# A change to a kernel

A Trainium2 kernel in Tile. Each change is traced through the code before it is run; then its result is given, and at the end why.

## The inputs

From the reference program:

~~~python
D_MODEL = 1024
BATCH = 1
SEQ = 512
DEPTH = 2
N_A = DEPTH // 2
N_B = DEPTH - N_A
GLA_HEADS = 4
GLA_QK = D_MODEL // 2
GLA_V = D_MODEL
GLA_HEAD_K = GLA_QK // GLA_HEADS
GLA_HEAD_V = GLA_V // GLA_HEADS
GATE_RANK = 16
GATE_TAU = 16.0
GLA_CHUNK = 64
GLA_IN = 2 * GLA_QK + 2 * GLA_V + GATE_RANK
SB_HEADS = 16
SB_HEAD_DIM = D_MODEL // SB_HEADS
BLOCK_Q = 128
D_FF = 4 * D_MODEL
DEEPNORM_ALPHA = (2.0 * DEPTH) ** 0.25
DEEPNORM_BETA = (8.0 * DEPTH) ** -0.25
LN_EPS = 1e-5
RMS_EPS = 1e-6
kernel_name = "yoco_gla_stickbreaking_deepnorm"
_drawn_inputs = setup_inputs
def setup_inputs(seed: int = 0) -> dict:
    key = jax.random.key(seed)
    ks = jax.random.split(key, 16)
    nrm = lambda k, shape, s: jax.random.normal(k, shape, jnp.float32) * s
    return {
        "x": nrm(ks[0], (BATCH, SEQ, D_MODEL), 1.0),
        "gla_w_in": nrm(ks[1], (N_A, D_MODEL, GLA_IN), D_MODEL ** -0.5),
        "gla_w_a2": nrm(ks[2], (N_A, GATE_RANK, GLA_QK), GATE_RANK ** -0.5),
        "gla_b_a": nrm(ks[3], (N_A, GLA_QK), 0.1),
        "gla_norm_g": 1.0 + nrm(ks[4], (N_A, GLA_HEAD_V), 0.02),
        "gla_w_o": nrm(ks[5], (N_A, GLA_V, D_MODEL), GLA_V ** -0.5 * DEEPNORM_BETA),
        "kv_w": nrm(ks[6], (D_MODEL, 2 * D_MODEL), D_MODEL ** -0.5),
        "sb_w_q": nrm(ks[7], (N_B, D_MODEL, D_MODEL), D_MODEL ** -0.5),
        "sb_w_o": nrm(ks[8], (N_B, D_MODEL, D_MODEL), D_MODEL ** -0.5 * DEEPNORM_BETA),
        "mlp_w_up": nrm(ks[9], (DEPTH, D_MODEL, D_FF), D_MODEL ** -0.5),
        "mlp_w_down": nrm(ks[10], (DEPTH, D_FF, D_MODEL), D_FF ** -0.5 * DEEPNORM_BETA),
        "ln_g": 1.0 + nrm(ks[11], (DEPTH, 2, D_MODEL), 0.02),
        "ln_b": nrm(ks[12], (DEPTH, 2, D_MODEL), 0.02),
    }
def setup_inputs(seed=0):
    import zlib
    import numpy as np
    out = dict(_drawn_inputs(seed))
    spreads = {}
    factors = {'gla_b_a': 6.289, 'gla_norm_g': 8.0}
    for name, (base, spread) in spreads.items():
        noise = np.random.default_rng([zlib.crc32(name.encode()), seed]).standard_normal(out[name].shape)
        drawn = base * np.exp(spread * noise) if base else spread * noise
        out[name] = __import__('jax').numpy.asarray(drawn.astype(out[name].dtype))
    for name, factor in factors.items():
        out[name] = (out[name] * factor).astype(out[name].dtype)
    return out
~~~

## The kernel

This version passes the check below.

~~~python
import math
from contextlib import ExitStack
import concourse.bass as bass
import concourse.tile as tile
from concourse import mybir
from concourse._compat import with_exitstack
F32 = mybir.dt.float32
F32R = mybir.dt.float32r
I32 = mybir.dt.int32
AF = mybir.ActivationFunctionType
ALU = mybir.AluOpType
P = 128
S = 512
D = 1024
NT = S // P
NK = D // P
DFF = 4096
QK = 512
HV = 256
GH = 4
RANK = 16
CH = 64
SBH = 16
DH = 64
ALPHA = 4.0 ** 0.25
LN_EPS = 1e-5
RMS_EPS = 1e-6
ZCAP = 40.0
@with_exitstack
def yoco_kernel(ctx: ExitStack, tc: tile.TileContext, x, gla_w_in, gla_w_a2, gla_b_a, gla_norm_g,
                gla_w_o, kv_w, sb_w_q, sb_w_o, mlp_w_up, mlp_w_down, ln_g, ln_b, out):
    nc = tc.nc
    x2 = x[0]
    out2 = out[0]
    w_in = gla_w_in[0]
    const = ctx.enter_context(tc.tile_pool(name="const", bufs=1))
    big = ctx.enter_context(tc.tile_pool(name="big", bufs=1))
    wts = ctx.enter_context(tc.tile_pool(name="wts", bufs=1))
    psp = ctx.enter_context(tc.tile_pool(name="psp", bufs=8, space=bass.MemoryType.PSUM))
    uid = [0]
    def nm(s):
        uid[0] += 1
        return f"{s}{uid[0]}"
    def bank():
        return psp.tile([P, 512], F32, tag="b", name=nm("ps"))
    def row_tile():
        return big.tile([P, D], F32, tag="h", bufs=4, name=nm("h"))
    def unit(dtype):
        return big.tile([P, 4, 512], dtype, tag="T", bufs=8, name=nm("T"))
    def split_piece(src, a):
        raw = wts.tile([P, 1024], F32, tag="raw", bufs=3, name=nm("raw"))
        nc.sync.dma_start(out=raw.rearrange("p (a b) -> p a b", a=a), in_=src)
        return split_tile(raw, a)
    def split_tile(raw, a):
        v = lambda w: w.rearrange("p (a b) -> p a b", a=a)
        hi = wts.tile([P, 1024], F32R, tag="hi", bufs=6, name=nm("hi"))
        nc.scalar.activation(hi, raw, AF.Copy)
        lo = wts.tile([P, 1024], F32R, tag="lo", bufs=6, name=nm("lo"))
        nc.vector.tensor_tensor(lo, raw, hi.bitcast(F32), op=ALU.subtract)
        return v(hi), v(lo)
    def block(w, r0, c0):
        return w[r0:r0 + 256, c0:c0 + 512].rearrange("(a p) c -> p a c", p=P)
    def pieces_512(w, r0, nkt, c0):
        got = []
        for kp in range(nkt // 2):
            hi, lo = split_piece(block(w, r0 + 256 * kp, c0), 2)
            got += [(hi[:, 0, :], lo[:, 0, :]), (hi[:, 1, :], lo[:, 1, :])]
        return got
    def piece_128(w, c0):
        hi, lo = split_piece(w[:, c0:c0 + 128].rearrange("(a p) c -> p a c", p=P), 8)
        return [(hi[:, k, :], lo[:, k, :]) for k in range(8)]
    def mm3(ps, a, b, first, last):
        nc.tensor.matmul(ps, lhsT=a[0], rhs=b[0], start=first, stop=False)
        nc.tensor.matmul(ps, lhsT=a[0], rhs=b[1], start=False, stop=False)
        nc.tensor.matmul(ps, lhsT=a[1], rhs=b[0], start=False, stop=last)
    def put(hi, lo, ps, keep=lambda ins: ins):
        keep(nc.scalar.activation(hi, ps, AF.Copy))
        keep(nc.vector.tensor_tensor(lo, ps, hi.bitcast(F32), op=ALU.subtract))
    class Split:
        def __init__(self, n=2):
            self.hi, self.lo = [], []
            for _ in range(n):
                self.grow()
        def grow(self):
            self.hi.append(unit(F32R))
            self.lo.append(unit(F32R))
        def k(self, kt, c0=0, cn=512):
            u, i = divmod(kt, 4)
            return self.hi[u][:, i, c0:c0 + cn], self.lo[u][:, i, c0:c0 + cn]
    def transpose_into(sp, u, t, src, **how):
        ps = bank()
        for i in range(4):
            nc.tensor.transpose(out=ps[:, 128 * i:128 * i + 128], in_=src[:, 128 * i:128 * i + 128], identity=ident)
        c = slice(128 * t, 128 * t + 128)
        put(sp.hi[u][:, :, c], sp.lo[u][:, :, c], ps.rearrange("p (a b) -> p a b", a=4), **how)
    nc.scalar.preload_act_table_set("natural_log_exp_and_others")
    def tri(pool, name, dtype, val, fill, pattern, op, mult, base=0):
        t = pool.tile([P, P], dtype, name=name)
        nc.gpsimd.memset(t, val)
        nc.gpsimd.affine_select(out=t, in_=t, pattern=pattern, compare_op=op, fill=fill, base=base,
                                channel_multiplier=mult)
        return t
    ident = tri(const, "ident", F32, 0.0, 1.0, [[-1, P]], ALU.not_equal, 1)
    mhalf = const.tile([P, GH * NT], F32, name="mhalf")
    nc.gpsimd.memset(mhalf, -0.5)
    def lnvec(l, i):
        g = const.tile([P, D], F32, tag="lng", name=nm("lng"))
        b = const.tile([P, D], F32, tag="lnb", name=nm("lnb"))
        nc.sync.dma_start(out=g, in_=ln_g[l, i].partition_broadcast(P))
        nc.sync.dma_start(out=b, in_=ln_b[l, i].partition_broadcast(P))
        return g, b
    def lncols(l, i):
        g = const.tile([P, NK], F32, tag="gcol", name=nm("gcol"))
        b = const.tile([P, NK], F32, tag="bcol", name=nm("bcol"))
        nc.sync.dma_start(out=g, in_=ln_g[l, i].rearrange("(k p) -> p k", p=P))
        nc.sync.dma_start(out=b, in_=ln_b[l, i].rearrange("(k p) -> p k", p=P))
        return g, b
    def small(n, tag):
        return const.tile([P, n], F32, tag=tag, bufs=2, name=nm(tag))
    class Rows:
        def __init__(self):
            self.h = row_tile()
            self.st = self.less = None
        def add(self, n, ps, first, last=False, op=ALU.add):
            h = self.h[:, 512 * n:512 * n + 512]
            if first:
                nc.vector.scalar_tensor_tensor(h, h, ALPHA, ps, op0=ALU.mult, op1=op)
            else:
                nc.vector.tensor_tensor(h, h, ps, op=op)
            if last:
                self.stat(n, h)
        def stat(self, n, h):
            if self.st is None:
                self.st = const.tile([P, 2, 6], F32, tag="bst", bufs=5, name=nm("bst"))
            nc.vector.bn_stats(out=self.st[:, n, :], in_=h)
        def stats(self):
            mv = small(2, "mv")
            nc.vector.bn_aggr(out=mv, in_=self.st)
            self.st = None
            ve = small(1, "ve")
            nc.vector.tensor_scalar(ve, mv[:, 1:2], LN_EPS, None, op0=ALU.add)
            rs = small(1, "rs")
            nc.gpsimd.tensor_tensor(rs, ve, mhalf[:, 0:1], op=ALU.pow)
            self.mean, self.rs = mv[:, 0:1], rs
        def centre(self):
            nc.vector.tensor_scalar(self.h, self.h, self.mean, self.rs, op0=ALU.subtract, op1=ALU.mult)
        def affine(self, vec):
            for v, op in zip(vec, (ALU.mult, ALU.add)):
                for n in range(2):
                    c = slice(512 * n, 512 * n + 512)
                    nc.vector.tensor_tensor(self.h[:, c], self.h[:, c], v[:, c], op=op)
        def stats_apart(self, work):
            room = work()
            junk = room[:, 0:D]
            total, less, squares, ve, rs = (room[:, D + 8 * i:D + 8 * i + 1] for i in range(5))
            nc.scalar.activation(junk, self.h, AF.Copy, accum_out=total)
            nc.vector.tensor_scalar(less, total, -1.0 / D, None, op0=ALU.mult)
            nc.scalar.activation(junk, self.h, AF.Square, bias=less, accum_out=squares)
            nc.vector.tensor_scalar(ve, squares, 1.0 / D, LN_EPS, op0=ALU.mult, op1=ALU.add)
            nc.gpsimd.tensor_tensor(rs, ve, mhalf[:, 0:1], op=ALU.pow)
            self.less, self.rs = less, rs
        def norm(self, vec, done, pieces):
            g, b = vec
            h = self.h
            if self.less is not None:
                first = nc.vector.scalar_tensor_tensor(h, h, self.less, g, op0=ALU.add, op1=ALU.mult)
            else:
                first = nc.vector.scalar_tensor_tensor(h, h, self.mean, g, op0=ALU.subtract, op1=ALU.mult)
            tc.keep_in_program_order(first)
            for c in pieces:
                nc.vector.scalar_tensor_tensor(h[:, c], h[:, c], self.rs, b[:, c], op0=ALU.mult, op1=ALU.add)
                done(c)
    def turn_affine(sp, u, t, src, cols, y):
        g, b = cols
        ps = bank()
        for i in range(4):
            nc.tensor.transpose(out=ps[:, 128 * i:128 * i + 128], in_=src[:, 128 * i:128 * i + 128], identity=ident)
        for i in range(4):
            k, c = 4 * u + i, slice(128 * i, 128 * i + 128)
            nc.scalar.activation(y[:, c], ps[:, c], AF.Identity, bias=b[:, k:k + 1], scale=g[:, k:k + 1])
        c = slice(128 * t, 128 * t + 128)
        put(sp.hi[u][:, :, c], sp.lo[u][:, :, c], y.rearrange("p (a b) -> p a b", a=4))
    def by_tiles(mm):
        for t in range(NT):
            mm(t)
            yield t
            if t > 0:
                yield ~(t - 1)
    def finish(steps, cols, hs, sp, work):
        def turn(t, work):
            for u in range(2):
                turn_affine(sp, u, t, hs[t].h[:, 512 * u:512 * u + 512], cols, work())
        rest = list(range(NT))
        for t in steps:
            if t < 0:
                turn(~t, work)
                rest.remove(~t)
            else:
                hs[t].stats()
                hs[t].centre()
        return [lambda work, t=t: turn(t, work) for t in rest]
    def rows(sp, t, pcs, ks):
        ps = bank()
        for i, k in enumerate(ks):
            mm3(ps, sp.k(k, 128 * t, 128), pcs[i], i == 0, i == len(ks) - 1)
        return ps
    def cols(sp, pcs, mid=None):
        ps = bank()
        for k in range(8):
            if mid:
                mid(k)
            mm3(ps, pcs[k], sp.k(k), k == 0, k == 7)
        return ps
    K8 = range(8)
    A0, A1 = slice(0, 64), slice(64, P)
    def seven(a1, a2, weights, pool, hs, fresh, norms=(), mid=None, ends=False):
        tt = nc.vector.tensor_tensor
        lo_t, hi_t = slice(0, 256), slice(256, 512)
        a11, a21, a12, a22 = a1[:, :, lo_t], a1[:, :, hi_t], a2[:, :, lo_t], a2[:, :, hi_t]
        bs = []
        def more(b, h, k, j):
            nc.gpsimd.dma_start(out=b.rearrange("p (a b) -> p a b", a=2), in_=weights(k, h, j), accum_op=ALU.add)
        for h in range(2):
            four_b = []
            for k, j, other in ((1, 1, (0, 1)), (0, 1, (0, 0)), (0, 0, None), (1, 0, None)):
                b = pool.tile([P, 1024], F32, tag="B", bufs=8, name=nm("B"))
                nc.sync.dma_start(out=b.rearrange("p (a b) -> p a b", a=2), in_=weights(k, h, j))
                if other:
                    more(b, h, *other)
                four_b.append(b)
            bs.append(four_b)
        def split_a(a):
            u = unit(F32R)
            put(u[:, :, lo_t], u[:, :, hi_t], a)
            return lambda k, s: (u[:, k, 128 * s:128 * s + 128], u[:, k, 256 + 128 * s:384 + 128 * s])
        def split_b(i):
            got = []
            for h in range(2):
                hi, lo = split_tile(bs[h][i], 2)
                got += [(hi[:, 0, :], lo[:, 0, :]), (hi[:, 1, :], lo[:, 1, :])]
            return got
        def plain_b(k, j):
            got = []
            for h in range(2):
                hi, lo = split_piece(weights(k, h, j), 2)
                got += [(hi[:, 0, :], lo[:, 0, :]), (hi[:, 1, :], lo[:, 1, :])]
            return got
        seen = set()
        ys, xs, zs = ([None, None] for _ in range(3))
        def add(s, banks, i, j, last=False):
            hs[2 * i + s].add(j, banks[s], fresh and (i, j, s) not in seen, last and 2 * i + s in norms,
                              ALU.subtract if j else ALU.add)
            seen.add((i, j, s))
        def part(s, a, b, banks, opens, closes):
            if opens:
                banks[s] = bank()
            for k in range(4):
                for x, y in ((0, 0), (0, 1), (1, 0)):
                    nc.tensor.matmul(banks[s], lhsT=a(k, s)[x], rhs=b[k][y],
                                     start=opens and (k, x, y) == (0, 0, 0),
                                     stop=closes and (k, x, y) == (3, 1, 0), skip_group_check=True)
        def product(a, b, banks, opens, closes, i, j, last=False):
            for s in range(2):
                part(s, a, b, banks, opens, closes)
                add(s, banks, i, j, last)
        s1, s2 = (lambda u: (u[:, :, lo_t], u[:, :, hi_t]))(unit(F32))
        product(split_a(a11), split_b(2), ys, True, False, 0, 0)
        second = split_a(a12), split_b(3)
        if mid:
            mid()
        minus = lambda out, a, b: nc.vector.scalar_tensor_tensor(out, a, -1.0, b, op0=ALU.mult, op1=ALU.subtract)
        tt(s2, a11, a21, op=ALU.subtract)
        seventh = split_a(s2)
        tt(s1, a22, a21, op=ALU.subtract)
        third = split_a(s1), split_b(1)
        minus(s2, s1, a11)
        for h, (b22, b12, b11, b21) in enumerate(bs):
            if ends:
                more(b11, h, 0, 1)
                more(b11, h, 1, 1)
            else:
                tt(b11, b22, b11, op=ALU.add)
        product(*second, xs, True, True, 0, 0, last=True)
        fourth = split_a(s2), split_b(2)
        product(*third, zs, True, False, 1, 1)
        minus(a12, a12, s2)
        for h, (b22, b12, b11, b21) in enumerate(bs):
            if ends:
                for k, j in ((0, 0), (0, 1), (1, 1)):
                    more(b21, h, k, j)
            else:
                tt(b21, b21, b11, op=ALU.add)
        product(*fourth, ys, False, False, 0, 1)
        p3, p7 = (split_a(a12), plain_b(1, 1)), (seventh, split_b(0))
        p4 = split_a(a22), split_b(3)
        for s in range(2):
            part(s, *p3, zs, False, True)
            add(s, zs, 0, 1, last=True)
            yield s
        for s in range(2):
            part(s, *p7, ys, False, False)
            add(s, ys, 1, 1, last=True)
            yield ~s
        for s in range(2):
            part(s, *p4, ys, False, True)
            add(s, ys, 1, 0, last=True)
            yield 2 + s
    gl = tc.tile_pool(name="gla", bufs=1, reuse_waits="tile")
    glp = gl.__enter__()
    gp = tc.tile_pool(name="gate", bufs=1, reuse_waits="tile")
    amask = tri(glp, "amask", I32, 1, 0.0, [[1, P]], ALU.is_ge, -1)
    normg = glp.tile([P, HV], F32, name="normg")
    cs = glp.tile([P, GH, S], F32, name="cs")
    ss = glp.tile([P, GH, NT], F32, name="ss")
    rstd = glp.tile([P, GH, NT], F32, name="rstd")
    gtp = gp.__enter__()
    onerow = gtp.tile([CH, 1], F32, name="onerow")
    nc.gpsimd.memset(onerow, 0.0)
    nc.gpsimd.affine_select(out=onerow, in_=onerow, pattern=[[0, 1]], compare_op=ALU.not_equal, fill=1.0,
                            base=-RANK, channel_multiplier=1)
    def gate_weights():
        wa_raw = gtp.tile([P, 8, RANK], F32, name="wa_raw")
        nc.sync.dma_start(out=wa_raw, in_=w_in[:, 2 * QK + 2 * D:].rearrange("(a p) c -> p a c", p=P))
        wa = gtp.tile([P, 8, P], F32R, name="wa")
        nc.gpsimd.memset(wa.bitcast(F32), 0.0)
        nc.scalar.activation(wa[:, :, 0:RANK], wa_raw, AF.Copy)
        nc.vector.tensor_tensor(wa[:, :, 32:32 + RANK], wa_raw, wa[:, :, 0:RANK].bitcast(F32), op=ALU.subtract)
        a2 = gtp.tile([P, QK], F32, name="a2")
        nc.gpsimd.memset(a2, 0.0)
        for o in (0, CH):
            nc.sync.dma_start(out=a2[o:o + RANK, :], in_=gla_w_a2[0])
            nc.sync.dma_start(out=a2[o + RANK:o + RANK + 1, :], in_=gla_b_a[0:1, :])
            nc.sync.dma_start(out=a2[o + 32:o + 32 + RANK, :], in_=gla_w_a2[0])
        a2_hi = gtp.tile([P, QK], F32R, name="a2_hi")
        a2_lo = gtp.tile([P, QK], F32R, name="a2_lo")
        put(a2_hi, a2_lo, a2)
        nc.sync.dma_start(out=normg, in_=gla_norm_g[0].partition_broadcast(P))
        return wa, a2_hi, a2_lo
    xs, pss = [row_tile() for _ in range(NT)], [bank() for _ in range(NT)]
    pcs = []
    xT = Split()
    vT = [(unit(F32R), unit(F32R)) for _ in range(2)]
    warm = bank()
    for i in range(9):
        nc.tensor.transpose(out=warm[:, :P], in_=ident, identity=ident)
    todo = []
    for u in range(2):
        for t in range(NT):
            nc.sync.dma_start(out=xs[t][:, 512 * u:512 * u + 512],
                              in_=x2[128 * t:128 * t + 128, 512 * u:512 * u + 512])
            if t % 2 == 0:
                trio = [wts.tile([P, 1024], dt, tag=tag, bufs=n, name=nm(tag))
                        for tag, dt, n in (("raw", F32, 3), ("hi", F32R, 6), ("lo", F32R, 6))]
            raw, hi, lo = (w[:, 512 * (t % 2):512 * (t % 2) + 512] for w in trio)
            k = 4 * u + t
            nc.sync.dma_start(out=raw, in_=w_in[128 * k:128 * k + 128, 2 * QK:2 * QK + 512])
            transpose_into(xT, u, t, xs[t][:, 512 * u:512 * u + 512], keep=tc.keep_in_program_order)
            put(hi, lo, raw, keep=tc.keep_in_program_order)
            pcs.append((hi, lo))
            if k == 5:
                wa, a2_hi, a2_lo = gate_weights()
            todo.append([(t, q) for q in range(4 * u, k)] + [(j, k) for j in range(t + 1)])
            for i in range((10, 4)[k] if k < 2 else 0):
                nc.tensor.transpose(out=warm[:, :P], in_=ident, identity=ident)
            for j, kk in todo.pop(0) if len(todo) > 1 else ():
                mm3(pss[j], xT.k(kk, 128 * j, 128), pcs[kk], kk == 0, kk == 7)
    for j, kk in todo.pop():
        mm3(pss[j], xT.k(kk, 128 * j, 128), pcs[kk], kk == 0, kk == 7)
    for t in range(NT):
        put(vT[0][0][:, t, :], vT[0][1][:, t, :], pss[t])
    gmask = gtp.tile([P, S], F32, name="gmask")
    nc.gpsimd.memset(gmask, 1.0)
    nc.gpsimd.memset(gmask.rearrange("p (c i) -> p c i", i=CH)[:, :, 0:1], 0.0)
    ps = bank()
    for k in range(8):
        xh, xl = xT.k(k)
        nc.tensor.matmul(ps, lhsT=wa[:, k, :], rhs=xh, start=(k == 0), stop=False)
        nc.tensor.matmul(ps, lhsT=wa[:, k, :], rhs=xl, start=False, stop=(k == 7))
    a1 = gtp.tile([P, S], F32R, name="a1")
    nc.scalar.activation(a1[:CH, :], ps[:CH, :], AF.Identity, bias=onerow)
    nc.vector.scalar_tensor_tensor(a1[CH:, :], ps[:CH, :], onerow, a1[:CH, :].bitcast(F32), op0=ALU.add,
                                   op1=ALU.subtract)
    pcs = pieces_512(w_in, 0, 8, 2 * QK + 512)
    for h in range(GH):
        ps = rows(xT, h, pcs, K8)
        put(vT[1][0][:, h, :], vT[1][1][:, h, :], ps)
        ps = bank()
        c = slice(128 * h, 128 * h + 128)
        nc.tensor.matmul(ps, lhsT=a2_hi[:, c], rhs=a1, start=True, stop=False)
        nc.tensor.matmul(ps, lhsT=a2_lo[:, c], rhs=a1, start=False, stop=True)
        e = gtp.tile([P, S], F32, tag="e", bufs=3, name=nm("e"))
        nc.vector.tensor_scalar(e, ps, -1.0, ZCAP, op0=ALU.mult, op1=ALU.min)
        nc.scalar.activation(e, e, AF.Exp)
        nc.scalar.activation(e, e, AF.Ln, bias=1.0)
        nc.vector.scalar_tensor_tensor(e, ps, -1.0, e, op0=ALU.mult, op1=ALU.max)
        nc.vector.tensor_tensor_scan(cs[:, h, :], gmask, e, 0.0, op0=ALU.mult, op1=ALU.add)
    os_ = [row_tile() for _ in range(NT)]
    gp.__exit__(None, None, None)
    hp = tc.tile_pool(name="heads", bufs=1, reuse_waits="tile")
    hdp = hp.__enter__()
    def g2(dtype=F32):
        return hdp.tile([P, 512], dtype, tag="g2", bufs=16, name=nm("g"))
    def halves(src, n=512):
        hi, lo = g2(F32R), g2(F32R)
        put(hi[:, :n], lo[:, :n], src[:, :n])
        return hi, lo
    c4 = lambda a: a.rearrange("p (t c i) -> p t c i", c=2, i=CH)
    class Head:
        def __init__(self, h):
            self.h = h
        def decays(self):
            h = self.h
            b = cs[:, h, :]
            b3 = b.rearrange("p (c i) -> p c i", i=CH)
            last = b3[:, :, CH - 1:CH]
            self.e1, self.e2, self.e3 = g2(), g2(), g2()
            nc.vector.tensor_tensor(self.e3.rearrange("p (c i) -> p c i", i=CH), b3,
                                    last.broadcast_to([P, 8, CH]), op=ALU.subtract)
            nc.scalar.activation(self.e2, b, AF.Exp, scale=1.0 / 16.0)
            nc.scalar.activation(self.e3, self.e3, AF.Exp, scale=1.0 / 16.0)
            nc.scalar.activation(self.e1, b, AF.Exp, scale=-1.0 / 16.0)
            dec = hdp.tile([P, NT, 2], F32, tag="dec", bufs=2, name=nm("dec"))
            nc.scalar.activation(dec.rearrange("p a (b o) -> p (a b) o", o=1), last, AF.Exp, scale=-1.0 / 16.0)
            self.dec2 = hdp.tile([P, NT, 1], F32, tag="dec2", bufs=2, name=nm("dec2"))
            nc.vector.tensor_tensor(self.dec2, dec[:, :, 0:1], dec[:, :, 1:2], op=ALU.mult)
            self.fq = hdp.tile([P, NT, 2, 1], F32, tag="fq", bufs=2, name=nm("fq"))
            self.fk = hdp.tile([P, NT, 2, 1], F32, tag="fk", bufs=2, name=nm("fk"))
            nc.gpsimd.memset(self.fq, 1.0)
            nc.gpsimd.memset(self.fk, 1.0)
            nc.gpsimd.tensor_copy(out=self.fq[:, :, 1, :], in_=dec[:, :, 0:1])
            nc.gpsimd.tensor_copy(out=self.fk[:, :, 0, :], in_=dec[:, :, 1:2])
        def keys(self):
            ps = cols(xT, piece_128(w_in, QK + 128 * self.h))
            self.kd, self.ke, self.k2 = self.e2, self.e3, g2()
            nc.vector.tensor_tensor(self.ke, ps, self.e3, op=ALU.mult)
            nc.vector.tensor_tensor(self.kd, ps, self.e2, op=ALU.mult)
            nc.vector.tensor_tensor(c4(self.k2), c4(self.ke), self.fk.broadcast_to([P, NT, 2, CH]), op=ALU.mult)
        def queries(self):
            ps = cols(xT, piece_128(w_in, 128 * self.h))
            self.qd, self.q2 = self.e1, g2()
            nc.vector.scalar_tensor_tensor(self.qd, ps, 128.0 ** -0.5, self.e1, op0=ALU.mult, op1=ALU.mult)
            nc.vector.tensor_tensor(c4(self.q2), c4(self.qd), self.fq.broadcast_to([P, NT, 2, CH]), op=ALU.mult)
            self.q2 = halves(self.q2)
        def scores(self):
            kd, qd, ke = self.kd, self.qd, self.ke
            kps = bank()
            for t in range(NT - 1):
                c = slice(128 * t, 128 * t + 128)
                nc.tensor.transpose(out=kps[:, c], in_=self.k2[:, c], identity=ident)
            self.kr = halves(kps, 384)
            aps = bank()
            for t in range(NT):
                c = slice(128 * t, 128 * t + 128)
                early, later = slice(128 * t, 128 * t + CH), slice(128 * t + CH, 128 * t + 128)
                for rows_, w, a, b in ((A0, kd, early, early), (A1, kd, later, later), (A0, ke, early, later)):
                    nc.tensor.matmul(aps[rows_, b], lhsT=w[:, a], rhs=qd[:, b], start=True, stop=True)
            att = g2()
            nc.gpsimd.memset(att, 0.0)
            for rows_, b in ((A0, slice(0, P)), (A1, slice(CH, P))):
                v = lambda w: w[rows_, :].rearrange("p (t c) -> p t c", t=NT)[:, :, b]
                nc.vector.copy_predicated(v(att), amask[rows_, b].unsqueeze(1).broadcast_to([64, NT, b.stop - b.start]),
                                          v(aps))
            self.att = halves(att)
        def outputs(self):
            h = self.h
            vc = 256 * (h % 2)
            v = lambda t: tuple(w[:, t, vc:vc + HV] for w in vT[h // 2])
            part = lambda w, t: tuple(a[:, 128 * t:128 * t + 128] for a in w)
            sts, splits = [None], [None]
            for t in range(NT - 1):
                ups = bank()[:, :HV]
                mm3(ups, part(self.kr, t), v(t), True, True)
                st = hdp.tile([P, HV], F32, tag="state", bufs=4, name=nm("state"))
                if t == 0:
                    nc.vector.tensor_copy(out=st, in_=ups)
                else:
                    nc.vector.scalar_tensor_tensor(st, sts[t], self.dec2[:, t, :], ups, op0=ALU.mult, op1=ALU.add)
                sts.append(st)
                splits.append([hdp.tile([P, HV], F32R, tag="split", bufs=6, name=nm("split")) for _ in range(2)])
                put(*splits[-1], st)
            for t in range(NT):
                ops = bank()[:, :HV]
                mm3(ops, part(self.att, t), v(t), True, t == 0)
                if t > 0:
                    mm3(ops, part(self.q2, t), splits[t], False, True)
                junk = hdp.tile([P, HV], F32, tag="junk", bufs=2, name=nm("junk"))
                nc.scalar.activation(junk, ops, AF.Square, accum_out=ss[:, h, t:t + 1])
                nc.vector.tensor_tensor(os_[t][:, HV * h:HV * h + HV], ops, normg, op=ALU.mult)
            nc.vector.tensor_scalar(ss[:, h, :], ss[:, h, :], 1.0 / HV, RMS_EPS, op0=ALU.mult, op1=ALU.add)
            nc.gpsimd.tensor_tensor(rstd[:, h, :], ss[:, h, :], mhalf[:, :NT], op=ALU.pow)
    heads = [Head(h) for h in range(GH)]
    heads[0].decays()
    heads[0].keys()
    heads[0].queries()
    for h in range(1, GH):
        heads[h].decays()
        heads[h].keys()
        heads[h - 1].scores()
        heads[h].queries()
        heads[h - 1].outputs()
    onT = []
    def gate(t, n, pcs):
        ps = rows(xT, t, pcs, K8)
        sg = sgs()
        nc.scalar.activation(sg, ps, AF.Silu)
        for j in range(2):
            h = 2 * n + j
            c = slice(HV * h, HV * h + HV)
            nc.vector.scalar_tensor_tensor(os_[t][:, c], os_[t][:, c], rstd[:, h, t:t + 1],
                                           sg[:, HV * j:HV * j + HV], op0=ALU.mult, op1=ALU.mult)
    def turn_gated(t, n):
        ps = bank()
        for i in range(4):
            c = slice(128 * i, 128 * i + 128)
            nc.tensor.transpose(out=ps[:, c], in_=os_[t][:, 512 * n + 128 * i:512 * n + 128 * i + 128], identity=ident)
        nc.scalar.activation(onT[n][:, :, 128 * t:128 * t + 128], ps.rearrange("p (a b) -> p a b", a=4), AF.Copy)
    pcs = pieces_512(w_in, 0, 8, 2 * QK + D)
    heads[3].scores()
    sgs = g2
    gate(0, 0, pcs)
    heads[3].outputs()
    hp.__exit__(None, None, None)
    op = tc.tile_pool(name="gated", bufs=1, reuse_waits="tile")
    opp = op.__enter__()
    def sgs():
        return opp.tile([P, 512], F32, tag="sg", bufs=4, name=nm("sg"))
    onT.append(unit(F32))
    for t in (1, 2, 3):
        gate(t, 0, pcs)
        turn_gated(t - 1, 0)
    pcs = pieces_512(w_in, 0, 8, 2 * QK + D + 512)
    onT.append(unit(F32))
    gate(0, 1, pcs)
    turn_gated(3, 0)
    for t in (1, 2, 3):
        gate(t, 1, pcs)
        turn_gated(t - 1, 1)
    tc.keep_in_program_order(nc.scalar.preload_act_table_set("sigmoid_and_others"))
    hs = [Rows() for _ in range(NT)]
    for t in range(NT):
        nc.sync.dma_start(out=hs[t].h, in_=x2[128 * t:128 * t + 128, :])
    vec, vcols = lnvec(0, 0), lncols(0, 0)
    steps = seven(*onT, lambda k, h, j: block(gla_w_o[0], 512 * k + 256 * h, 512 * j), opp, hs, True, norms=range(NT),
                  mid=lambda: turn_gated(3, 1), ends=True)
    hT = Split()
    late = finish(steps, vcols, hs, hT, sgs)
    op.__exit__(None, None, None)
    gl.__exit__(None, None, None)
    NG = DFF // 512
    def mlp(l, hT, late, vec, done):
        ml = tc.tile_pool(name=nm("mlp"), bufs=1, reuse_waits="tile")
        mlp_ = ml.__enter__()
        def four():
            return mlp_.tile([P, 4, 512], F32, tag="s2", bufs=3, name=nm("s2"))
        def work(n=1):
            return four()[:, 0:n, :].rearrange("p a b -> p (a b)")
        def up(g):
            pcs = pieces_512(mlp_w_up[l], 0, 8, 512 * g)
            pss = [bank() for _ in range(4)]
            for c0, cn in ((0, 256), (256, 256)) if g == 0 else ((0, 512),):
                steps = [(k, f) for k in range(6) for f in range(4)] + [(k, f) for f in range(4) for k in (6, 7)]
                for k, f in steps:
                    if g == 0 and c0 == f == 0 and (k == 5 or k == 4 and len(late) > 1):
                        late.pop(0)(work)
                    mm3(pss[f][:, c0:c0 + cn], tuple(w[:, 128 * f:128 * f + 128] for w in pcs[k]),
                        hT.k(k, c0, cn), k == 0, k == 7)
            s2 = four()
            for f in range(4):
                nc.scalar.activation(s2[:, f, :], pss[f], AF.Relu)
                if g < NG - 2 or f % 2:
                    nc.vector.tensor_tensor(s2[:, f, :], pss[f], s2[:, f, :], op=ALU.mult)
                else:
                    nc.scalar.activation(s2[:, f, :], s2[:, f, :], AF.Square)
            return s2
        def down(g, **how):
            return seven(*sq[g:g + 2], lambda k, h, j: block(mlp_w_down[l], 512 * (g + k) + 256 * h, 512 * j), mlp_,
                         hs, g == 0, **how)
        sq = [up(0), up(1)]
        for h in hs:
            h.affine(vec)
        for g in range(0, NG - 2, 2):
            sq.append(up(g + 2))
            for _ in down(g):
                pass
            sq.append(up(g + 3))
        steps = down(NG - 2, norms=range(NT) if l == 0 else (2, 3), ends=True)
        got = done(steps, work)
        ml.__exit__(None, None, None)
        return got
    h2T = Split(0)
    def done0(steps, work):
        h2T.grow()
        h2T.grow()
        return finish(steps, lncols(0, 1), hs, h2T, work)
    late = mlp(0, hT, late, vec, done0)
    sbx = tc.tile_pool(name="sb", bufs=1, reuse_waits="tile")
    sbp = sbx.__enter__()
    low = tri(sbp, "low", F32, 0.0, -1.0e30, [[-1, P]], ALU.is_gt, 1)
    begin = sbp.tile([P, 6 * P], F32, name="begin")
    nc.gpsimd.memset(begin, 0.0)
    nc.gpsimd.memset(begin[:, 511:512], 1.0)
    begins = (begin[:, 0:512], begin[:, 128:640], begin[:, 256:768])
    kls = [sbp.tile([P, 2, S], F32R, name=f"kl{i}") for i in range(2)]
    for kl in kls:
        nc.gpsimd.memset(kl[DH:P, 0, :].bitcast(F32), 0.0)
        nc.gpsimd.memset(kl[0:DH, 1, :].bitcast(F32), 0.0)
    def chain():
        return sbp.tile([P, S], F32, tag="w", bufs=6, name=nm("w"))
    vs = [unit(F32), unit(F32)]
    for n in range(2):
        pcs = pieces_512(kv_w, 0, 8, D + 512 * n)
        for t in range(NT):
            nc.scalar.activation(vs[n][:, t, :], rows(h2T, t, pcs, K8), AF.Copy)
            if late:
                late.pop(0)(chain)
    HALVES = ((A0, A1), (A1, A0))
    class Pair:
        def __init__(self, p):
            self.p = p
        def keys(self):
            ps = cols(h2T, piece_128(kv_w, P * self.p))
            self.kh = sbp.tile([P, 2, S], F32R, tag="kh", bufs=2, name=nm("kh"))
            self.kl = kls[self.p % 2]
            for a, (own, other) in enumerate(HALVES):
                nc.scalar.activation(self.kh[own, a, :], ps[own, :], AF.Copy)
                nc.vector.tensor_tensor(self.kl[own, a, :], ps[own, :], self.kh[own, a, :].bitcast(F32),
                                        op=ALU.subtract)
                nc.gpsimd.tensor_copy(out=self.kh[other, a, :], in_=self.kh[own, a, :])
        def queries(self, mid=None):
            ps = cols(h2T, piece_128(sb_w_q[0], P * self.p), mid)
            self.qs = sbp.tile([P, 2, S], F32R, tag="qs", bufs=2, name=nm("qs"))
            for a, (own, other) in enumerate(HALVES):
                nc.scalar.activation(self.qs[own, a, :], ps[own, :], AF.Copy, scale=DH ** -0.5)
                nc.vector.scalar_tensor_tensor(self.qs[other, a, :], ps[own, :], DH ** -0.5,
                                               self.qs[own, a, :].bitcast(F32), op0=ALU.mult, op1=ALU.subtract)
        def weights(self):
            self.ws = []
            for kind, segs in ((0, ((0, 3, 0),)), (1, ((0, 2, 0), (0, 0, 384))), (0, ((1, 3, 0),)),
                               (1, ((1, 2, 0), (1, 0, 384))), (2, ((0, 1, 0), (1, 1, 256)))):
                z = bank()
                for a, i, f in segs:
                    q = self.qs[:, a, P * i:P * i + P]
                    n = P * (i + 1)
                    for k, end in ((self.kh, False), (self.kl, True)):
                        nc.tensor.matmul(z[:, f:f + n], lhsT=q, rhs=k[:, a, 0:n], start=not end, stop=end)
                z4 = z.rearrange("p (b c) -> p b c", c=P)
                last = (z4[:, 3:4, :], z4[:, 2:4, :], z4[:, 1::2, :])[kind]
                nc.vector.tensor_tensor(last, last, low.unsqueeze(1).broadcast_to([P, last.shape[1], P]), op=ALU.add)
                r = sbp.tile([P, S + 1], F32, tag="r", bufs=3, name=nm("r"))
                w = chain()
                nc.gpsimd.memset(r[:, S:S + 1], 1.0)
                rb = r[:, 0:S]
                nc.scalar.activation(rb, z, AF.Sigmoid, scale=-1.0)
                nc.scalar.activation(w, z, AF.Sigmoid)
                down = rb[:, ::-1]
                nc.vector.tensor_tensor_scan(down, down, begins[kind][:, ::-1], 1.0, op0=ALU.mult, op1=ALU.max)
                (nc.vector if kind == 2 else nc.gpsimd).tensor_tensor(w, w, r[:, 1:S + 1], op=ALU.mult)
                self.ws.append((segs, w))
        def turn(self):
            self.wt = [sbp.tile([P, 13 * P], F32, tag="wt", bufs=2, name=nm("wt")) for _ in range(2)]
            for segs, w in self.ws:
                ps = bank()
                for b in range(4):
                    nc.tensor.transpose(out=ps[:, P * b:P * b + P], in_=w[:, P * b:P * b + P], identity=ident)
                for a, i, f in segs:
                    wt = self.wt[a]
                    base = wt[:, P * i:P * i + P]
                    to = bass.AP(base.tensor, base.offset, [list(base.ap[0]), [3 * P, i + 1], [1, P]])
                    nc.scalar.activation(to, ps[:, f:f + P * (i + 1)].rearrange("p (a b) -> p a b", b=P), AF.Copy)
                yield
        def outputs(self, hi, lo):
            ops = bank()
            for j in range(NT):
                n = P * (NT - j)
                for a in range(2):
                    hd = 2 * self.p + a
                    nc.tensor.matmul(ops[HALVES[a][0], P * j:512],
                                     lhsT=vs[hd // 8][:, j, DH * (hd % 8):DH * (hd % 8) + DH],
                                     rhs=self.wt[a][:, 512 * j:512 * j + n], start=(j == 0), stop=(j == NT - 1),
                                     skip_group_check=True)
            put(hi, lo, ops)
    NP = SBH // 2
    TAKE = {4: 1, 5: 1, 6: 1, 7: 1}
    pairs = [Pair(p) for p in range(NP)]
    oA = Split(1)
    parts = [(oA.hi[0][:, i, :], oA.lo[0][:, i, :]) for i in range(4)]
    vec, vcols = lnvec(0, 1), lncols(1, 0)
    pairs[0].keys()
    pairs[0].queries()
    pairs[1].keys()
    pairs[0].weights()
    pairs[1].queries()
    for p in range(NP):
        if p + 2 < NP:
            pairs[p + 2].keys()
            made = pairs[p].turn()
            pairs[p + 2].queries(lambda k: [next(made, None) for _ in range(TAKE.get(k, 0))])
            for _ in made:
                pass
        else:
            n = p - (NP - 2)
            pcs = pieces_512(sb_w_o[0], 0, 4, 512 * n)
            made = pairs[p].turn()
            for t in range(NT):
                hs[t].add(n, rows(oA, t, pcs, range(4)), True)
                for _ in range((0, 1, 2, 2)[t]):
                    next(made, None)
        if p + 1 < NP:
            pairs[p + 1].weights()
        if 1 <= p <= NT:
            hs[p - 1].affine(vec)
        if p in (4, 6):
            u = unit(F32R)
            parts += [(u[:, i, :], u[:, 2 + i, :]) for i in range(2)]
        pairs[p].outputs(*parts[p])
    pcs = [pieces_512(sb_w_o[0], 512, 4, 512 * n) for n in range(2)]
    h3T = Split()
    vec = lnvec(1, 0)
    def part2(t):
        c = slice(P * t, P * t + P)
        pss = [bank(), bank()]
        for n, k in ((0, 0), (0, 1), (0, 2), (1, 0), (0, 3), (1, 1), (1, 2), (1, 3)):
            mm3(pss[n], tuple(o[:, c] for o in parts[4 + k]), pcs[n][k], k == 0, k == 3)
        for n in range(2):
            hs[t].add(n, pss[n], False, True)
    late = finish(by_tiles(part2), vcols, hs, h3T, chain)
    sbx.__exit__(None, None, None)
    def done1(steps, work):
        vec = lnvec(1, 1)
        def store(t, c):
            nc.sync.dma_start(out=out2[128 * t:128 * t + 128, c], in_=hs[t].h[:, c])
        def norm(t):
            cuts = (0, 1024) if t < NT - 1 else (0, 512, 768, 1024)
            hs[t].norm(vec, lambda c: store(t, c), [slice(*c) for c in zip(cuts, cuts[1:])])
        for t in steps:
            if t < 0:
                norm(~t)
            elif t < 2:
                hs[t].stats_apart(lambda: work(4))
            else:
                hs[t].stats()
        norm(2)
        norm(3)
    mlp(1, h3T, late, vec, done1)
_INS = ['x', 'gla_w_in', 'gla_w_a2', 'gla_b_a', 'gla_norm_g', 'gla_w_o', 'kv_w', 'sb_w_q', 'sb_w_o',
        'mlp_w_up', 'mlp_w_down', 'ln_g', 'ln_b']
_OUTS = [((1, 512, 1024), 'float32')]
def kernel(**inputs):
    import numpy as _np
    import concourse.bacc as _bacc
    import concourse.tile as _tile
    from concourse import mybir as _mybir
    from concourse.bass_utils import run_bass_kernel_spmd as _run
    nc = _bacc.Bacc("TRN2", target_bir_lowering=False, num_devices=1)
    arrays, args = {}, []
    for name in _INS:
        a = _np.ascontiguousarray(inputs[name])
        arrays[f"in_{name}_dram"] = a
        args.append(nc.dram_tensor(f"in_{name}_dram", a.shape, _mybir.dt.from_np(a.dtype), kind="ExternalInput").ap())
    for i, (shape, dtype) in enumerate(_OUTS):
        dt = _mybir.dt.from_np(_np.dtype(dtype))
        args.append(nc.dram_tensor(f"out_{i}_dram", shape, dt, kind="ExternalOutput").ap())
    with _tile.TileContext(nc) as tc:
        yoco_kernel(tc, *args)
    r = _run(nc, [arrays], core_ids=[0])
    got = tuple(r.results[0][f"out_{i}_dram"] for i in range(len(_OUTS)))
    return got[0]
~~~

## The check

Each version is built for the chip and then run in the instruction-level simulator with its race detector on. The run must end, and the outputs must be finite and agree with the reference within bounds. A version can fail by a data race, a semaphore race, a deadlock, NaN or inf, wrong values, a read of memory that it has not written, or a refusal by the build. The simulator fills memory that was never written with NaN and refuses most reads of bytes that still belong to an earlier tile. Tile gives a tile its slot at its first write; tiles of one tag take their slots in the order in which the code first writes them, while other ready work may be reordered; a deadlock over slots is found when the kernel is built.

## Change 1, to the kernel above

~~~diff
--- before.py
+++ after.py
@@ -357,13 +357,12 @@
             transpose_into(xT, u, t, xs[t][:, 512 * u:512 * u + 512], keep=tc.keep_in_program_order)
             put(hi, lo, raw, keep=tc.keep_in_program_order)
             pcs.append((hi, lo))
-            if k == 5:
-                wa, a2_hi, a2_lo = gate_weights()
             todo.append([(t, q) for q in range(4 * u, k)] + [(j, k) for j in range(t + 1)])
             for i in range((10, 4)[k] if k < 2 else 0):
                 nc.tensor.transpose(out=warm[:, :P], in_=ident, identity=ident)
             for j, kk in todo.pop(0) if len(todo) > 1 else ():
                 mm3(pss[j], xT.k(kk, 128 * j, 128), pcs[kk], kk == 0, kk == 7)
+    wa, a2_hi, a2_lo = gate_weights()
     for j, kk in todo.pop():
         mm3(pss[j], xT.k(kk, 128 * j, 128), pcs[kk], kk == 0, kk == 7)
     for t in range(NT):
@@ -600,10 +599,6 @@
     nc.gpsimd.memset(begin, 0.0)
     nc.gpsimd.memset(begin[:, 511:512], 1.0)
     begins = (begin[:, 0:512], begin[:, 128:640], begin[:, 256:768])
-    kls = [sbp.tile([P, 2, S], F32R, name=f"kl{i}") for i in range(2)]
-    for kl in kls:
-        nc.gpsimd.memset(kl[DH:P, 0, :].bitcast(F32), 0.0)
-        nc.gpsimd.memset(kl[0:DH, 1, :].bitcast(F32), 0.0)
     def chain():
         return sbp.tile([P, S], F32, tag="w", bufs=6, name=nm("w"))
     vs = [unit(F32), unit(F32)]
@@ -617,32 +612,33 @@
     class Pair:
         def __init__(self, p):
             self.p = p
+        def part(self, tag):
+            return sbp.tile([P, S], F32R, tag=tag, bufs=2, name=nm(tag))
         def keys(self):
             ps = cols(h2T, piece_128(kv_w, P * self.p))
-            self.kh = sbp.tile([P, 2, S], F32R, tag="kh", bufs=2, name=nm("kh"))
-            self.kl = kls[self.p % 2]
-            for a, (own, other) in enumerate(HALVES):
-                nc.scalar.activation(self.kh[own, a, :], ps[own, :], AF.Copy)
-                nc.vector.tensor_tensor(self.kl[own, a, :], ps[own, :], self.kh[own, a, :].bitcast(F32),
-                                        op=ALU.subtract)
-                nc.gpsimd.tensor_copy(out=self.kh[other, a, :], in_=self.kh[own, a, :])
+            self.k = self.part("kh"), self.part("kl")
+            put(*self.k, ps)
         def queries(self, mid=None):
             ps = cols(h2T, piece_128(sb_w_q[0], P * self.p), mid)
-            self.qs = sbp.tile([P, 2, S], F32R, tag="qs", bufs=2, name=nm("qs"))
-            for a, (own, other) in enumerate(HALVES):
-                nc.scalar.activation(self.qs[own, a, :], ps[own, :], AF.Copy, scale=DH ** -0.5)
-                nc.vector.scalar_tensor_tensor(self.qs[other, a, :], ps[own, :], DH ** -0.5,
-                                               self.qs[own, a, :].bitcast(F32), op0=ALU.mult, op1=ALU.subtract)
+            self.q = qh, ql = self.part("qh"), self.part("ql")
+            nc.scalar.activation(qh, ps, AF.Copy, scale=DH ** -0.5)
+            nc.vector.scalar_tensor_tensor(ql, ps, DH ** -0.5, qh.bitcast(F32), op0=ALU.mult, op1=ALU.subtract)
+        def scores(self):
+            zs = [bank() for _ in range(5)]
+            for steps in (((0, 3, 0, 0), (1, 3, 2, 0)), ((0, 2, 1, 0), (1, 1, 4, 256)), ((0, 1, 4, 0), (1, 2, 3, 0)),
+                          ((0, 0, 1, 384), (1, 0, 3, 384))):
+                for x, y in ((0, 0), (0, 1), (1, 0)):
+                    for a, i, b, f in steps:
+                        own = HALVES[a][0]
+                        n = P * (i + 1)
+                        nc.tensor.matmul(zs[b][:, f:f + n], lhsT=self.q[x][own, P * i:P * i + P], rhs=self.k[y][own, 0:n],
+                                         start=(x + y == 0), stop=(x == 1), skip_group_check=True)
+            return zs
         def weights(self):
             self.ws = []
-            for kind, segs in ((0, ((0, 3, 0),)), (1, ((0, 2, 0), (0, 0, 384))), (0, ((1, 3, 0),)),
-                               (1, ((1, 2, 0), (1, 0, 384))), (2, ((0, 1, 0), (1, 1, 256)))):
-                z = bank()
-                for a, i, f in segs:
-                    q = self.qs[:, a, P * i:P * i + P]
-                    n = P * (i + 1)
-                    for k, end in ((self.kh, False), (self.kl, True)):
-                        nc.tensor.matmul(z[:, f:f + n], lhsT=q, rhs=k[:, a, 0:n], start=not end, stop=end)
+            zs = self.scores()
+            for z, (kind, segs) in zip(zs, ((0, ((0, 3, 0),)), (1, ((0, 2, 0), (0, 0, 384))), (0, ((1, 3, 0),)),
+                                            (1, ((1, 2, 0), (1, 0, 384))), (2, ((0, 1, 0), (1, 1, 256))))):
                 z4 = z.rearrange("p (b c) -> p b c", c=P)
                 last = (z4[:, 3:4, :], z4[:, 2:4, :], z4[:, 1::2, :])[kind]
                 nc.vector.tensor_tensor(last, last, low.unsqueeze(1).broadcast_to([P, last.shape[1], P]), op=ALU.add)
@@ -680,7 +676,7 @@
                                      skip_group_check=True)
             put(hi, lo, ops)
     NP = SBH // 2
-    TAKE = {4: 1, 5: 1, 6: 1, 7: 1}
+    TAKE = {4: 2, 5: 1, 6: 1, 7: 1}
     pairs = [Pair(p) for p in range(NP)]
     oA = Split(1)
     parts = [(oA.hi[0][:, i, :], oA.lo[0][:, i, :]) for i in range(4)]
@@ -695,15 +691,13 @@
             pairs[p + 2].keys()
             made = pairs[p].turn()
             pairs[p + 2].queries(lambda k: [next(made, None) for _ in range(TAKE.get(k, 0))])
-            for _ in made:
-                pass
         else:
             n = p - (NP - 2)
             pcs = pieces_512(sb_w_o[0], 0, 4, 512 * n)
             made = pairs[p].turn()
             for t in range(NT):
                 hs[t].add(n, rows(oA, t, pcs, range(4)), True)
-                for _ in range((0, 1, 2, 2)[t]):
+                for _ in range(((0, 1, 2, 2), (1, 1, 2, 1))[n][t]):
                     next(made, None)
         if p + 1 < NP:
             pairs[p + 1].weights()
~~~

### Trace

1. The diff, hunk by hunk.
- Hunk 1: `gate_weights()` moves from trip `k == 5` to after the load loop. It touches `wa_raw`, `wa`, `a2`, `a2_hi`, `a2_lo`, `normg`.
- Hunk 2: the fixed `kls` tiles and their two zero memsets are removed.
- Hunk 3: keys and queries become `[P, S]` F32R tiles, tags `kh`, `kl`, `qh`, `ql`, two slots each. A new `scores()` takes five banks of tag `b` and issues K=64 matmuls on partitions 0-63 (`A0`) or 64-127 (`A1`). `weights()` uses those banks.
- Hunk 4: `TAKE[4]` goes from 1 to 2.
- Hunk 5: the loop that drains `made` is removed; the step counts for p = 7 become (1, 1, 2, 1).

2. Hunk 1. Outside `gate_weights()`, `wa` is first read by the matmuls after `gmask`, `a2_hi` in the `for h in range(GH)` loop, `normg` in `Head.outputs`. All come after the new call. The tiles are in `gtp` and `glp`, with no shared tag, so no slot order changes.

3. Hunk 2 and the new operands. The zeros were needed because the old matmuls contracted all 128 partitions. Now `put(*self.k, ps)` writes all of both key tiles, and the activation and `scalar_tensor_tensor` write all of `qh` and `ql`. `lhsT` and `rhs` both take `[own, ...]`, so both start on partition 0 or both on 64, as one row tile requires. The three products qh·kh, qh·kl, ql·kh drop only ql·kl, as `mm3` does. Each tile is 2 KiB per partition against 4 KiB before, so SBUF use shrinks. Waits removed: only those on the GpSimd memsets and copies.

4. Slots of `kh`, `kl`, `qh`, `ql`. Code order: keys0, queries0, keys1, weights0, queries1, then trip p: keys(p+2), queries(p+2), weights(p+1). keys(p+2) needs pair p's slot, last read in weights(p), written one trip earlier. Two slots are enough.

5. Generator counts. `turn()` yields once per entry of `self.ws`, five times, each yield after that entry's work. For p = 0..5, `mid(k)` gives 2+1+1+1 = 5 calls. For p = 6: 0+1+2+2 = 5. For p = 7: 1+1+2+1 = 5. All five entries are emitted before `outputs` reads `self.wt`, so with these counts the removed drain loop would have nothing left to do. The five `w` tiles of pair p are all turned before weights(p+1) takes five more of the six slots.

6. Coverage of the banks in `scores()`, tuples (a, i, b, f), n = 128(i+1):
- group 1: head 0, bank 0, columns 0:512; head 1, bank 2, 0:512.
- group 2: head 0, bank 1, 0:384; head 1, bank 4, 256:512.
- group 3: head 0, bank 4, 0:256; head 1, bank 3, 0:384.
- group 4: head 0, bank 1, 384:512; head 1, bank 3, 384:512.

These match `segs` in `weights()`: bank 4 is `(0, 1, 0), (1, 1, 256)`, banks 1 and 3 hold i = 2 at 0 and i = 0 at 384. Every column of all five banks is written before the Sigmoid reads.

7. Written-bits. `start=(x + y == 0)` holds on the first matmul of each segment, `stop=(x == 1)` on the third. Can a second `start` clear an open group? The Trainium skill, "PSUM — Partial Sum Buffer", states that the first matmul clears the bits of the whole bank, not the data. Within each group the two segments use different banks (0/2, 1/4, 4/3, 1/3). Group 3's start on bank 4 comes after group 2's segment there has issued all three matmuls; group 4's starts on banks 1 and 3 likewise follow finished segments. Sums survive, provided the writes land apart.

8. PSUM slots. The five banks are first written in order 0, 2, 1, 4, 3. Earlier holders of the eight slots (among them the `cols` bank, the five transpose banks of `turn`) have readers that do not depend on these matmuls. No cycle forms.

9. Do two row tiles write one bank at once? Banks 0 and 1 are written only from `A0`, banks 2 and 3 only from `A1`. Bank 4 gets both. Group 2 by hand, in TensorE order:
- (0,0): bank 1 from A0; bank 4 from A1
- (0,1): bank 1 from A0; bank 4 from A1
- (1,0): bank 1 from A0; bank 4 columns 256:512 from A1, `stop`

Group 3 begins at once with `(0, 1, 4, 0)`: bank 4 columns 0:256 from A0, `start`. So the last matmul of group 2 and the first of group 3 are neighbours on TensorE, use different row tiles, and both write all 128 partitions of `zs[4]`, since `lhsT` has 128 columns.

10. What orders those two? The Trainium skill, "TensorE: Matmul & The Clock Gate", states that matmuls in different row groups run concurrently, starting about 4 ns apart; they start and end in program order, but overlap. Each streams 256 columns, far longer than 4 ns. The Trainium skill, "PSUM — Partial Sum Buffer", states that different row tiles may not access one bank at the same time, that software has to synchronise them, and that such writes raised a collision error. Tile gives two TensorE instructions queue order only. No semaphore, no reader and no full-height matmul stands between the two lines in the code. The columns are disjoint, so no data dependency exists either, while the collision goes by bank and quadrant.

11. Could reordering separate them? Other TensorE work might be slotted between, but that adds no completion wait between the two row tiles. The old code had no such pair: its matmuls on this bank used all 128 rows. The col-tiled writes in `outputs` are a different case, allowed by the same page. `skip_group_check=True` concerns accumulation groups and adds no ordering. Whether the builder refuses this pair before simulation is not in the printed lines.

12. Weighing. Steps 2 to 8 close: coverage, bits, counts and slots hold. The one open fault is the pair of unordered writes to `zs[4]` from rows 64-127 and rows 0-63, met first in `pairs[0].weights()` and again in every pair. The placement of `(1, 1, 4, 256)` last in group 2 and `(0, 1, 4, 0)` first in group 3 makes them adjacent. The values would otherwise be right, so the result hangs on this pair. The forecast is a PSUM bank conflict reported as a data race.

Verdict before the run: it fails with a data race (chance of passing: 30 in 100).

### Result

The version failed with a data race.

~~~text
PsumBankConflict: PSUM bank conflict (core 0): PE WRITE(ps842_5014) and the earlier PE WRITE(ps842_5014) both use PSUM bank 1, partitions 0-31, and nothing orders them: the earlier instruction is PE instruction #2911 and engine PE is only synchronized with PE instructions through #2875. PSUM collision: two Tensor Engine matmuls from different row tiles (stationary operands at SBUF partitions 64 and 0, tiling mode 64x128) write the same PSUM bank quadrant (partitions 0-127 and 0-127) without ordering. The PE array runs different row tiles of one tiling mode concurrently; on trn2 this is NRT error 1004 (PSUM_COLLISION) at 4 or more fp32 columns per matmul and silently wrong sums at 1-2 columns.
Prior Instruction I-5026 :  PE Matmult out=[dt.float32@ps842_5014_set+256:[[512, 128], [1, 256]]] in=[dt.float32r@kh824_4936_set+32768:[[512, 64], [1, 256]], dt.float32r@ql831_4972_set+32896:[[512, 64], [1, 128]]] start_tensor_calc=False stop_tensor_calc=True tile_size=(64, 128) tile_position=(64, 0) 
Current Instruction I-5027 :  PE Matmult out=[dt.float32@ps842_5014_set:[[512, 128], [1, 256]]] in=[dt.float32r@kh824_4936_set:[[512, 64], [1, 256]], dt.float32r@qh830_4971_set+128:[[512, 64], [1, 128]]] start_tensor_calc=True stop_tensor_calc=False tile_size=(64, 128) tile_position=(0, 0) 
~~~

## Trying a fix

Steps 9 and 10 found it: `ps842` is `zs[4]`; I-5026 (`ql831`, `kh824`, row tile 64, columns from 256) is #2911, I-5027 (`qh830`, row tile 0) follows, and PE is synchronized only through #2875. Each row tile needs its own bank.

~~~diff
--- before.py
+++ after.py
@@ -625,6 +625,6 @@
             nc.vector.scalar_tensor_tensor(ql, ps, DH ** -0.5, qh.bitcast(F32), op0=ALU.mult, op1=ALU.subtract)
         def scores(self):
-            zs = [bank() for _ in range(5)]
-            for steps in (((0, 3, 0, 0), (1, 3, 2, 0)), ((0, 2, 1, 0), (1, 1, 4, 256)), ((0, 1, 4, 0), (1, 2, 3, 0)),
+            zs = [bank() for _ in range(6)]
+            for steps in (((0, 3, 0, 0), (1, 3, 2, 0)), ((0, 2, 1, 0), (1, 1, 5, 256)), ((0, 1, 4, 0), (1, 2, 3, 0)),
                           ((0, 0, 1, 384), (1, 0, 3, 384))):
                 for x, y in ((0, 0), (0, 1), (1, 0)):
@@ -640,13 +640,16 @@
             for z, (kind, segs) in zip(zs, ((0, ((0, 3, 0),)), (1, ((0, 2, 0), (0, 0, 384))), (0, ((1, 3, 0),)),
                                             (1, ((1, 2, 0), (1, 0, 384))), (2, ((0, 1, 0), (1, 1, 256))))):
-                z4 = z.rearrange("p (b c) -> p b c", c=P)
-                last = (z4[:, 3:4, :], z4[:, 2:4, :], z4[:, 1::2, :])[kind]
-                nc.vector.tensor_tensor(last, last, low.unsqueeze(1).broadcast_to([P, last.shape[1], P]), op=ALU.add)
+                spans = ((z, 0, 256), (zs[5], 256, S)) if kind == 2 else ((z, 0, S),)
+                wide = 2 * P if kind == 1 else P
+                for zb, c0, c1 in spans:
+                    last = zb[:, c1 - wide:c1].rearrange("p (b c) -> p b c", c=P)
+                    nc.vector.tensor_tensor(last, last, low.unsqueeze(1).broadcast_to([P, last.shape[1], P]), op=ALU.add)
                 r = sbp.tile([P, S + 1], F32, tag="r", bufs=3, name=nm("r"))
                 w = chain()
                 nc.gpsimd.memset(r[:, S:S + 1], 1.0)
                 rb = r[:, 0:S]
-                nc.scalar.activation(rb, z, AF.Sigmoid, scale=-1.0)
-                nc.scalar.activation(w, z, AF.Sigmoid)
+                for zb, c0, c1 in spans:
+                    nc.scalar.activation(rb[:, c0:c1], zb[:, c0:c1], AF.Sigmoid, scale=-1.0)
+                    nc.scalar.activation(w[:, c0:c1], zb[:, c0:c1], AF.Sigmoid)
                 down = rb[:, ::-1]
                 nc.vector.tensor_tensor_scan(down, down, begins[kind][:, ::-1], 1.0, op0=ALU.mult, op1=ALU.max)
~~~

Head 1's `(1, 1)` segment moves to `zs[5]`, so no score bank is written from both row tiles. The last chain joins columns 0:256 of `zs[4]` and 256:512 of `zs[5]`; unwritten halves are not read, and masks fall on the same columns. Six of eight PSUM slots are now taken, but earlier holders have readers earlier in the code, so no slot cycle should form. A hidden fault in the half-height matmuls remains the main risk. Chance of passing: 87 in 100.

The patched version passed the check.

The run confirms that the patch cures the fault: `(1, 1, 5, 256)` gives each row tile its own score tiles, and no wait between the two row tiles is added, so the matmuls of the two heads may still overlap. "Each row tile needs its own bank" is stricter than the rule: a wait that orders the two row tiles' writes to a shared bank would also do. It gives up one more PSUM slot, so six of eight are held per pair, and the last chain takes two mask adds and four Sigmoid calls. The patched version was not run on a chip, and no hunk was tested alone.

## Why change 1 failed

The rule: TensorE writes from different row tiles of one tiling mode into one PSUM bank quadrant need ordering by software, because the array runs different row tiles of one tiling mode concurrently and Tile gives queue order only. Its hardware part is on the PSUM page that step 10 cites. Before the change `self.qs[:, a, ...]` and `k[:, a, 0:n]` spanned all 128 partitions, so no row tiling arose. A chip would be harmed: page and message give error 1004 from 4 columns up.

The trace in hindsight. Steps 9 and 10 decided it and hold. The name counter supports step 12's "met first in `pairs[0].weights()`": after `kh824`, `qh830`, `ql831` and six names for `pairs[1].keys()`, the five banks are 838 to 842, so `ps842` is `zs[4]`.

The result settles both doubts of step 11: the build did not refuse the pair, and no reordering put anything between the two matmuls that orders them. The trace named no second fault, and the patched version, which keeps the code checked in steps 2 to 5, showed none.

To carry over. When full-height matmuls become 64-row matmuls on partitions 0 and 64, list for each PSUM tile which row tiles write it, across group boundaries as well as inside groups. Disjoint columns and queue order do not protect a bank quadrant shared by different row tiles of one tiling mode.
